# A change to a kernel

A Trainium2 kernel in raw Bass. Each change is traced through the code before it is run; then its result is given, and at the end why.

## The inputs

From the reference program:

~~~python
D_MODEL = 2048
BATCH = 1
SEQ = 256
DEPTH = 2
MIX = D_MODEL
HALF = MIX // 2
HEAD_DIM = 128
N_HEADS = HALF // HEAD_DIM
POOL_WINDOWS = (2, 4, 8, 16)
POOL_GROUPS = len(POOL_WINDOWS)
POOL_GW = HALF // POOL_GROUPS
MOBA_BLOCK = 256
MOBA_TOPK = 3
MOBA_Q_CHUNK = 64
DSA_TOPK_MAX = 256
DSA_IDX_HEADS = 8
DSA_IDX_DIM = 64
DSA_Q_CHUNK = 128
CONV_WIDTH = 31
N_EVEN = (DEPTH + 1) // 2
N_ODD = DEPTH // 2
EVEN_WIDTHS = (HALF, HALF, HALF, HALF, MIX)
EVEN_IN = 4 * HALF + MIX
ODD_WIDTHS = (HALF, HALF, HALF, DSA_IDX_HEADS * DSA_IDX_DIM, DSA_IDX_HEADS, DSA_IDX_DIM, HALF, HALF, MIX)
ODD_IN = 5 * HALF + DSA_IDX_HEADS * DSA_IDX_DIM + DSA_IDX_HEADS + DSA_IDX_DIM + MIX
EPS = 1e-6
NEG_INF = -1e30
kernel_name = 'hybrid_pool_moba_dsa_conformer_trunk'
_drawn_inputs = setup_inputs
def setup_inputs(seed: int = 0) -> dict:
    key = jax.random.key(seed)
    ks = jax.random.split(key, 18)
    f32 = jnp.float32
    def nrm(k, shape, s):
        return jax.random.normal(k, shape, f32) * s
    return {
        'x': nrm(ks[0], (BATCH, SEQ, D_MODEL), 1.0),
        'c': nrm(ks[1], (BATCH, D_MODEL), 1.0),
        'norm_g': 1.0 + nrm(ks[2], (DEPTH, D_MODEL), 0.02),
        'ada_w': nrm(ks[3], (DEPTH, D_MODEL, 3 * D_MODEL), 0.5 * D_MODEL ** -0.5),
        'ada_b': nrm(ks[4], (DEPTH, 3 * D_MODEL), 0.02),
        'w_out': nrm(ks[5], (DEPTH, MIX, D_MODEL), MIX ** -0.5),
        'ev_w_in': nrm(ks[6], (N_EVEN, D_MODEL, EVEN_IN), D_MODEL ** -0.5),
        'pool_w': nrm(ks[7], (N_EVEN, POOL_GROUPS, POOL_GW, POOL_GW), POOL_GW ** -0.5),
        'pool_scale': 1.0 + nrm(ks[8], (N_EVEN, HALF), 0.1),
        'moba_qn': 1.0 + nrm(ks[9], (N_EVEN, HEAD_DIM), 0.02),
        'moba_kn': 1.0 + nrm(ks[10], (N_EVEN, HEAD_DIM), 0.02),
        'od_w_in': nrm(ks[11], (N_ODD, D_MODEL, ODD_IN), D_MODEL ** -0.5),
        'dsa_qn': 1.0 + nrm(ks[12], (N_ODD, HEAD_DIM), 0.02),
        'dsa_kn': 1.0 + nrm(ks[13], (N_ODD, HEAD_DIM), 0.02),
        'conv_w': nrm(ks[14], (N_ODD, CONV_WIDTH, HALF), CONV_WIDTH ** -0.5),
        'conv_b': nrm(ks[15], (N_ODD, HALF), 0.02),
        'conv_ln_g': 1.0 + nrm(ks[16], (N_ODD, HALF), 0.02),
        'conv_ln_b': nrm(ks[17], (N_ODD, HALF), 0.02),
    }
def setup_inputs(seed=0):
    import zlib
    import numpy as np
    out = dict(_drawn_inputs(seed))
    spreads = {}
    factors = {'norm_g': 5.089,
     'ada_b': 2.986,
     'pool_scale': 3.602,
     'moba_qn': 8.0,
     'moba_kn': 8.0,
     'dsa_qn': 8.0,
     'dsa_kn': 8.0,
     'conv_b': 8.0,
     'conv_ln_g': 8.0,
     'conv_ln_b': 8.0}
    for name, (base, spread) in spreads.items():
        noise = np.random.default_rng([zlib.crc32(name.encode()), seed]).standard_normal(out[name].shape)
        drawn = base * np.exp(spread * noise) if base else spread * noise
        out[name] = __import__('jax').numpy.asarray(drawn.astype(out[name].dtype))
    for name, factor in factors.items():
        out[name] = (out[name] * factor).astype(out[name].dtype)
    return out
~~~

## The kernel

This version passes the check below. Parts that the changes do not touch are left out, as marked.

~~~python
from contextlib import ExitStack
import concourse.bass as bass
from concourse import mybir
F32 = mybir.dt.float32
F32R = mybir.dt.float32r
ALU = mybir.AluOpType
ACT = mybir.ActivationFunctionType
AX_X = mybir.AxisListType.X
P = 128
D_MODEL = 2048
SEQ = 256
HALF = D_MODEL // 2
KC = D_MODEL // P
HC = HALF // P
QT = SEQ // P
# ... lines 16 to 19 left out
IDX_HEADS = 8
IDX_DIM = 64
CONV_WIDTH = 31
PAD = CONV_WIDTH - 1
KEYS = P + SEQ
U0, Q0, V0, G0, O0 = 0, 8, 24, 32, 48
AB1, QI1, KW1, Q1, V1, G1, O1 = 64, 80, 84, 85, 101, 109, 125
N_SLABS = 141
AHEAD = 2
K0, K1 = Q0 + 8, Q1 + 8
PIECE = 1024
UNITS = D_MODEL // P
GROUP = 4
# ... lines 33 to 43 stand in the diff
def wide_done(i):
    return 2 * (i + 1) + 4
C_C = 0
C_NORM = C_C + KC
C_ADAB = C_NORM + 2 * KC
C_PSC = C_ADAB + len(PIECES) * HC
C_QK = C_PSC + HC
C_CW = C_QK + 4
C_CB = C_CW + HC * CONV_WIDTH
# ... lines 53 to 58 stand in the diff
    first = 4 * UNITS
    for w0, w1, rate in UNIT_RATES:
# ... lines 61 to 67 left out
    for w0, w1, taps in ((72, 86, 7), (86, 94, 8), (94, 98, 3), (98, 101, 8), (101, 102, 4), (102, 104, 7),
                         (104, 106, 4), (106, 110, 6)):
# ... lines 70 to 75 left out
def build(nc, xT, params, pool_w, w_slabs, ada_units, x1_dram, outT):
    ctx = ExitStack()
    with ctx:
        def sb(name, shape, dt=F32):
            return ctx.enter_context(nc.sbuf_tensor(name, shape, dt))
        def sem(name):
            return ctx.enter_context(nc.semaphore(name))
        raw = sb("raw", [P, 4, 8, P])
# ... lines 84 to 90 stand in the diff
            pre = early.enter_context(nc.sbuf_tensor("pre", [P, RING - 4, PIECE], F32))
        both_g = sb("both_g", [P, KC, 2, SEQ], F32R)
        ghi, glo = both_g[:, :, 0, :], both_g[:, :, 1, :]
        X = sb("X", [P, KC, SEQ])
        V = sb("V", [P, QT, HALF])
        Y = sb("Y", [P, HC, SEQ])
        U = sb("U", [P, HC, PAD + SEQ])
        T = sb("T", [P, 2, SEQ])
        SG = sb("SG", [P, 2, SEQ])
        SP = sb("SP", [P, 2, KEYS])
# ... lines 101 to 105 left out
        ident = sb("ident", [P, P])
        ones = sb("ones", [P, P])
        QI = sb("QI", [P, IDX_HEADS // 2, SEQ])
        KW = sb("KW", [P, SEQ])
        KI = sb("KI", [P, SEQ])
        par = sb("par", [P, N_PAR])
        cact = sb("cact", [P, KC])
# ... lines 113 to 118 stand in the diff
        nm = sb("nm", [P, 2, QT])
        ls = sb("ls", [P, 2, QT])
# ... lines 121 to 128 left out
        psum = [ctx.enter_context(nc.psum_tensor(f"bank{i}", [P, 512], F32)) for i in range(8)]
        Z, S, PT, O, M, XB = psum[0:2], psum[2:4], psum[4], psum[5], psum[6], psum[7]
# ... lines 131 to 137 left out
        x_in = [sem(f"x_in{i}") for i in range(2)]
        raw_in = [sem(f"raw_in{i}") for i in range(4)]
        wide_in = [sem(f"wide_in{i}") for i in range(4)]
        ada_in = [sem(f"ada_in{i}") for i in range(RING)]
        hi_done = sem("hi_done")
        lo_done = sem("lo_done")
# ... lines 144 to 152 stand in the diff
        pool_self = sem("pool_self")
        dve_seq = sem("dve_seq")
# ... lines 155 to 163 left out
        q_read = sem("q_read")
# ... lines 165 to 169 left out
        qk_stat = sem("qk_stat")
# ... lines 171 to 174 left out
        gain_ready = sem("gain_ready")
# ... lines 176 to 182 left out
        pv_done, o_copied = sem("pv_done"), sem("o_copied")
# ... lines 184 to 192 left out
        def run(eng, w0, w1, step):
            with eng.Fori(0, (w1 - w0) // 2) as t:
                step(w0, t)
                step(w0 + 1, t)
            if (w1 - w0) % 2:
                step(w1 - 1, None)
        def now(w, t):
            return w if t is None else w + 2 * t
        def unit_slot(n):
            return n % RING if n < FIRST else n % 4
        def unit_uses(n, t):
            uses = n // RING + 1 if n < FIRST else -(-FIRST // RING) + (n - FIRST) // 4 + 1
            return uses if t is None else uses + t
        def unit_at(n):
            slot = unit_slot(n)
            return ada[:, slot, :] if slot < 4 else pre[:, slot - 4, :]
# ... lines 209 to 213 left out
        def x_written(eng, layer, count):
            last = (O0, O1)[layer] + count - 1
# ... lines 216 to 222 stand in the diff
            return w // 2 if t is None else w // 2 + t
        def wide_tiles(i):
# ... lines 225 to 227 left out
        def load_wide(eng, i):
            if i >= 4:
# ... lines 230 to 237 stand in the diff
                if w >= UNSPLIT + 2:
                    eng.wait_ge(lo_done, 2 * now(w, t) + half + 1)
                elif not half:
                    eng.wait_ge(pe_half, wide_done(w - 4))
# ... lines 242 to 252 left out
        def _(sp):
            sp.sem_inc(lo_done, 4 + 2 * UNSPLIT)
            sp.sem_inc(ada_done, 4)
            sp.dma_start(par[:], params).then_inc(par_in, 16)
            def load_units(n, count, t):
                for u in range(count):
                    unit = n + u if t is None else n + u + 4 * t
                    if n >= FIRST:
                        sp.wait_ge(ada_done, unit + 1)
                    elif unit >= RING:
# ... lines 263 to 301 stand in the diff
                    run(sp, w0, w1, step)
            for j in range(KC - 4, KC):
                w = O1 + j
                sp.wait_ge(z_free[w % 2], w // 2 + 2)
                sp.dma_start(outT[:, j:j + 1, :], X[:, j:j + 1, :]).then_inc(last_store, 16)
            sp.wait_ge(last_store, 4 * 16)
        @block.gpsimd
        def _(pool):
            n = [0]
            def own(ins):
# ... lines 312 to 319 stand in the diff
            pool.affine_select(out=ident[:], in_=ident[:], compare_op=ALU.not_equal, fill=1.0, base=0,
                               pattern=[[-1, P]], channel_multiplier=1).then_inc(const, 1)
            pool.memset(U[:, :, 0:PAD], 0.0).then_inc(const, 1)
            pool.iota(rc[:], pattern=[[1, 16]], base=1, channel_multiplier=0,
                      allow_small_or_imprecise_dtypes=True).then_inc(const, 1)
            for c0, c1, q0 in ((0, P, 0), (P, KEYS, P)):
                own(pool.iota(D[:, c0:c1], pattern=[[1, c1 - c0]], base=-q0, channel_multiplier=-1,
# ... lines 327 to 335 stand in the diff
                own(pool.partition_all_reduce(squared, squared, P, bass.bass_isa.ReduceOp.add))
                for q in range(QT):
                    pool.dma_start(qsum[:, q, w - Q1:w - Q1 + 1], squared[0:1, q * P:(q + 1) * P])\
                        .then_inc(q_sum[w % 2], 16)
            def slopes(layer, heads=range(HC)):
                mask = D if layer == 0 else MK
                for h in heads:
                    a = HC * layer + h
                    if a >= 2:
                        pool.wait_ge(s_added, a - 1)
                    pool.tensor_scalar(DS[:, a % 2, :], mask[:], 2.0 ** -(h + 1), None, ALU.mult)\
                        .then_inc(ds_ready, 1)
# ... lines 348 to 359 left out
            def add_square(j):
# ... lines 361 to 365 left out
                pool.sem_inc(stat_done, 1)
            def store_x(layer, m):
# ... lines 368 to 385 stand in the diff
            for c0, c1, q0 in ((0, P, 0), (P, KEYS, P)):
# ... lines 387 to 404 stand in the diff
                q_stats(w)
            pool.wait_ge(mask_ready, 1)
# ... lines 407 to 418 left out
        def _(act):
# ... lines 420 to 426 left out
            def hi(w, t, halves=(0, 1)):
                for half in halves:
                    slot = half_slot(w, half)
                    act.wait_ge(raw_in[slot], 16 * half_uses(w, half, t))
                    if w >= UNSPLIT + 2:
                        act.wait_ge(pe_half, 2 * now(w, t) + half + 1)
                    act.activation(whi[:, slot], raw[:, slot], ACT.Copy).then_inc(hi_done, 1)
# ... lines 434 to 438 left out
            def square_x(i, j):
                if i >= 2:
                    act.wait_ge(stat_done, i - 1)
                act.activation(T[:, i % 2, :], X[:, j, :], ACT.Square).then_inc(sq_done, 1)
            def full_h(chunks):
                for j in chunks:
                    col = shift_col(0, j)
                    act.wait_ge(xr_done, j + 1)
                    act.activation(X[:, j, :], X[:, j, :], ACT.Identity, bias=mod[:, col:col + 1])\
                       .then_inc(h_done, 1)
                    act.wait_ge(h_done, j + 1)
                    act.activation(hhi[:, j, :], X[:, j, :], ACT.Copy).then_inc(hhi_done, 1)
# ... lines 451 to 456 left out
            def step_qk(w, t, q0, kind, layer):
                hi(w + AHEAD, t)
                evict_qk(w, t, q0, kind, layer)
            def evict_qk(w, t, q0, kind, layer):
                product(w, t)
                gain = qgain[:, layer:layer + 1] if kind == "q" else 1.0
                act.activation(X[:, bass.ds(now(w, t) - q0, 1), :].rearrange("p a t -> p (a t)"),
                               Z[w % 2][:, 0:SEQ], ACT.Copy, scale=gain)
                if layer and w - q0 >= 2:
                    act.wait_ge(q_sum[w % 2], 16 * QT * ((w - q0) // 2))
                act.activation(T[:, w % 2, :], Z[w % 2][:, 0:SEQ], ACT.Square).then_inc(z_free[w % 2], 1)
# ... lines 468 to 504 left out
            def attend(layer, i):
# ... lines 506 to 526 left out
                if 0 <= i + 1 < HC:
                    col = C_QK + 2 * layer + 1
# ... lines 529 to 538 left out
            def pool_evict(g):
                act.wait_ge(pool_mm, g + 1)
                for o in range(2):
                    j = 2 * g + o
                    act.activation(Y[:, j, :], PT[:, o * SEQ:(o + 1) * SEQ], ACT.Copy,
                                   scale=par[:, C_PSC + j:C_PSC + j + 1]).then_inc(pool_out, 1)
# ... lines 545 to 547 left out
            act.activation(ctmp[:], par[:, C_C:C_C + KC], ACT.Exp, scale=-1.0).then_inc(cexp, 1)
            for l in range(2):
                own(act.activation(qgain[:, l:l + 1], par[:, C_QK + 2 * l:C_QK + 2 * l + 1], ACT.Copy,
                                   scale=float(P) ** -0.5))
# ... lines 552 to 593 stand in the diff
                    evict_v(w, V0, 0)
# ... lines 595 to 721 left out
        def _(pe):
# ... lines 723 to 725 left out
            def keep_warm(count, out=PT[:, 0:P]):
                for _ in range(count):
                    mm(out, ones[:], ident[:], start=True, stop=True)
# ... lines 729 to 765 left out
            def wide_chunk(layer, w0, c):
# ... lines 767 to 777 left out
                for s in range(count):
                    half, k = (count * c + s) // 8, (count * c + s) % 8
                    last = mm(wide(s), whi[:, half_slot(w0, half), k, :], hlo[:, c, :], start=False,
# ... lines 781 to 783 left out
            def unsplit_chunk(c):
                pe.wait_ge(h_done, c + 1)
                for s in range(WIDE[0]):
# ... lines 787 to 789 left out
                    last = mm(wide(s), wide_tiles(i)[:, k, :], X[:, c, :], start=(c == 0 and s % 2 == 0),
# ... lines 791 to 793 left out
            def slab_h(w, t):
                slab(w, t, hhi, hlo)
            def slab_g(w, t):
                slab(w, t, ghi, glo)
# ... lines 798 to 802 left out
            def x_stat(i, runtime=None):
                pe.wait_ge(sq_done, (i if runtime is None else runtime) + 1)
                by_token(M, T[:, i % 2, :], i % KC == 0, i % KC == KC - 1).then_inc(stat_done, 1)
            def spread_token(i):
                pe.wait_ge(diag_ready, i + 1)
# ... lines 808 to 835 stand in the diff
                pe.wait_ge(d_ready, g + 1)
# ... lines 837 to 868 left out
            def attend(layer, v0, w):
# ... lines 870 to 900 left out
                if 0 <= i - 2 < HC:
                    a, h = HC * layer + i - 2, i - 2
# ... lines 903 to 909 stand in the diff
                    mm(O[:, P:SEQ], V[:, 1, h * P:(h + 1) * P], PTs[:, a % 2, SEQ:KEYS],
                       start=False, stop=True).then_inc(pv_done, 1)
            def logits(hh):
                c, p0 = hh // 2, IDX_DIM * (hh % 2)
                keys = KW if p0 == 0 else KI
                if hh == 0:
                    pe.wait_ge(z_free[KW1 % 2], KW1 // 2 + 2)
# ... lines 917 to 921 left out
                mm(S[hh % 2][:, 0:P], QI[p0:p0 + IDX_DIM, c, 0:P], keys[p0:p0 + IDX_DIM, 0:P],
# ... lines 923 to 995 stand in the diff
                    slab_h(w, None)
# ... lines 997 to 1025 stand in the diff
            slab_h(85, None)
            pe.wait_ge(z_free[KW1 % 2], KW1 // 2 + 2)
# ... lines 1028 to 1037 left out
            for w in range(V1, 117):
# ... lines 1039 to 1048 left out
                if w == 110:
                    pe.wait_ge(conv_seq, N_TAPS)
                    for j in range(HC):
                        ins = mm(XB[:, 0:SEQ], ones[:], Y[:, j, :], start=(j == 0), stop=(j == HC - 1))
# ... lines 1053 to 1065 stand in the diff
            def seq(ins):
                n[0] += 1
                ins.then_inc(dve_seq, 1)
            def settle():
                dve.wait_ge(dve_seq, n[0])
            def lo(w, t, halves=(0, 1)):
                for half in halves:
                    s = half_slot(w, half)
# ... lines 1074 to 1112 stand in the diff
                scales = mod[:, p * HC + 4 * h0:p * HC + 4 * h1].rearrange("p (h c) -> p h c", c=4)[:, :, 0:2]
                out, gain = (a.rearrange("p (h c) -> p h c", c=2) for a in (
                    hgain[:, j:j + 2 * (h1 - h0)], par[:, col:col + 2 * (h1 - h0)]))
                return dve.scalar_tensor_tensor(out, scales, 1.0, gain, ALU.add, ALU.mult)
            def make_gain(layer, g, h0=0):
                dve.wait_ge(mod_done, H_PIECE[layer][g] + 1)
                gain_cols(layer, g, h0, 2).then_inc(gain_ready, 1)
# ... lines 1120 to 1137 left out
            def token_diag():
                for q in range(QT):
# ... lines 1140 to 1147 stand in the diff
                dve.scalar_tensor_tensor(X[:, j, :], X[:, j, :], hgain[:, j:j + 1], factors,
                                         ALU.mult, ALU.mult).then_inc(xr_done, 1)
            def lower_h(layer, j):
                col = shift_col(layer, j)
# ... lines 1152 to 1200 left out
            def pool_branch(g):
# ... lines 1202 to 1218 left out
                for c in range(2):
                    ins = dve.tensor_tensor(d[:, c, 0:win], src[:, c, 16:16 + win], u[:, c, 16:16 + win],
# ... lines 1221 to 1225 left out
            def attend(layer, i):
                if 0 <= i < HC:
# ... lines 1228 to 1232 left out
                    for q, (c0, c1) in enumerate(((0, P), (P, KEYS))):
                        ins = dve.scalar_tensor_tensor(SP[:, a % 2, c0:c1], S[a % 2][:, c0:c1],
# ... lines 1235 to 1264 left out
            def conv(w):
                for j, k in plan.get(w, ()):
# ... lines 1267 to 1271 left out
                    else:
                        dve.wait_ge(conv_seq, taps[0] - 1)
                        ins = dve.scalar_tensor_tensor(Y[:, j, :], U[:, j, k:k + SEQ], par[:, wcol:wcol + 1],
# ... lines 1275 to 1278 left out
            seq(dve.tensor_scalar(ctmp[:], ctmp[:], 1.0, None, ALU.add))
            settle()
# ... lines 1281 to 1357 stand in the diff
                divide(layer, i - 1)
                if w == v0:
                    if layer:
                        for home in range(2):
                            dve.wait_ge(q_sum[home], 16 * QT * HC // 2)
                    else:
                        dve.wait_ge(qk_stat, HC)
# ... lines 1365 to 1368 left out
                    dve.sem_inc(rr_ready, 1)
# ... lines 1370 to 1372 left out
                if w > g0:
                    split_gated(w - 1, None, g0, layer)
# ... lines 1375 to 1382 stand in the diff
                    plain(w, t)
                    split_gated(w - 1, t, g0, layer)
# ... lines 1385 to 1392 stand in the diff
                    last = w + AHEAD >= N_SLABS
                    if not last:
# ... lines 1395 to 1401 left out
            dve.wait_ge(mod_done, GATE[0] + 1)
            dve.wait_ge(xr_in[0], 16)
            step_o(O0, 0)(48, None)
# ... lines 1405 to 1411 stand in the diff
            dve.wait_ge(mod_done, GATE[0] + 2)
# ... lines 1413 to 1426 left out
            rsqrt(2, QT, M[:, 0:QT], D_MODEL)
# ... lines 1428 to 1434 stand in the diff
            units(64, None)
            make_h(1, range(4, 8))
            lo(66, None)
            units(65, None)
            lo(67, None)
# ... lines 1440 to 1448 stand in the diff
            units(68, None)
# ... lines 1450 to 1535 left out
            split_gated(O1 - 1, None, G1, 1)
# ... lines 1537 to 1547 stand in the diff
                else:
                    step_o(O1, 1)(w0, None)
# ... lines 1550 to 1554 left out
def kernel(**inputs):
# ... lines 1556 to 1561 left out
    def cols(v):
# ... lines 1563 to 1578 left out
    def wide(first):
        return first.transpose(2, 0, 1, 3).reshape(len(first), KC, P, P).transpose(0, 2, 1, 3)
# ... lines 1581 to 1583 left out
    def piece(a, kind, layer, n):
        if kind == "gate":
            return a[layer][..., 2 * D_MODEL + PIECE * n:2 * D_MODEL + PIECE * (n + 1)]
        parts = []
# ... lines 1588 to 1598 stand in the diff
           cols(inputs["dsa_qn"]), cols(inputs["dsa_kn"]),
# ... lines 1600 to 1617 left out
~~~

## The check

Each version is built for the chip and then run in the instruction-level simulator with its race detector on. The run must end, and the outputs must be finite and agree with the reference within bounds. A version can fail by a data race, a semaphore race, a deadlock, NaN or inf, wrong values, a read of memory that it has not written, or a refusal by the build. The simulator fills memory that was never written with NaN and refuses most reads of bytes that still belong to an earlier tile.

## Change 1, to the kernel above

~~~diff
--- before.py
+++ after.py
@@ -33,11 +33,12 @@
 FIRST = 4 * UNITS
 PIECES = [("h", 0, 0), ("h", 0, 1), ("h", 0, 2), ("h", 0, 3), ("h", 1, 0), ("h", 1, 1), ("gate", 0, 0),
           ("gate", 0, 1), ("h", 1, 2), ("h", 1, 3), ("gate", 1, 0), ("gate", 1, 1)]
-UNIT_RATES = ((10, 34, 2), (34, 37, 1), (37, 38, 2), (38, 43, 1), (43, 44, 2), (44, 46, 1), (46, 57, 2),
-              (57, 58, 1), (58, 61, 2), (61, 62, 1), (62, 70, 1), (70, 72, 2), (110, 111, 2), (112, 113, 2), (115, 117, 1), (121, 125, 1), (125, 132, 2))
+UNIT_RATES = ((14, 34, 2), (34, 37, 1), (37, 39, 2), (39, 40, 1), (40, 41, 2), (41, 42, 1), (42, 45, 2), (45, 46, 1),
+              (46, 62, 2), (62, 70, 1), (70, 72, 2), (110, 111, 2), (112, 113, 2), (115, 117, 1), (121, 125, 1),
+              (125, 132, 2))
 H_PIECE = {0: (0, 1, 2, 3), 1: (4, 5, 8, 9)}
 GATE = {0: 6, 1: 10}
-WIDE = (12, 8)
+WIDE = (16, 8)
 UNSPLIT = WIDE[0]
 RING = 12
 TILES = KC
@@ -53,6 +54,12 @@
 C_LG = C_CB + HC
 C_LB = C_LG + HC
 N_PAR = C_LB + HC
+def unit_part(unit):
+    p, u = unit // UNITS, unit % UNITS
+    if unit < FIRST:
+        q = u // 4
+        return HC * p + 4 * (q // 2) + q % 2 + 2 * (u % 2), u % 4 // 2
+    return HC * p + u // 2, u % 2
 def shift_col(layer, j):
     return HC * H_PIECE[layer][j // GROUP] + 4 * (j % GROUP // 2) + 2 + j % 2
 def units_at(w):
@@ -84,7 +91,7 @@
         whi = sb("whi", [P, 4, 8, P], F32R)
         wlo = sb("wlo", [P, 4, 8, P], F32R)
         ada = sb("ada", [P, 4, PIECE])
-        acc = sb("acc", [P, 2, PIECE])
+        crow = sb("crow", [P, D_MODEL])
         hhi = sb("hhi", [P, KC, SEQ], F32R)
         hlo = sb("hlo", [P, KC, SEQ], F32R)
         with ExitStack() as early:
@@ -113,6 +120,7 @@
         tab = sb("tab", [P, 1])
         ctmp = sb("ctmp", [P, KC])
         mod = sb("mod", [P, len(PIECES) * HC])
+        part = sb("part", [P, len(PIECES) * HC])
         hgain = sb("hgain", [P, KC])
         st = sb("st", [P, 5, 2 * KC])
         rr = sb("rr", [P, 2 * KC])
@@ -144,9 +152,7 @@
         pe_half = sem("pe_half")
         z_free = [sem(f"z_free{i}") for i in range(2)]
         ada_done = sem("ada_done")
-        acc_zero = sem("acc_zero")
-        mod_sum = sem("mod_sum")
-        half_sum = sem("half_sum")
+        c_diag, c_mm, c_row = sem("c_diag"), sem("c_mm"), sem("c_row")
         mod_done = sem("mod_done")
         cexp = sem("cexp")
         const = sem("const")
@@ -216,7 +222,13 @@
             for w in (last - 1, last):
                 eng.wait_ge(z_free[w % 2], w // 2 + 2)
         def wide(s):
-            return (Z[0], Z[1], S[0], S[1], PT, XB)[s // 2][:, s % 2 * SEQ:(s % 2 + 1) * SEQ]
+            return (Z[0], Z[1], S[0], S[1], PT, XB, M, O)[s // 2][:, s % 2 * SEQ:(s % 2 + 1) * SEQ]
+        def wide_head(n):
+            return (4, 5, 0, 1, 2, 3, 6, 7)[n]
+        def wide_square(n):
+            return (QI[:, n, :] if n < 4 else T[:, n - 4, :]) if n < 6 else (KW, KI)[n - 6][:]
+        def c_part(k):
+            return U[:, k // 2, PAD + P * (k % 2):PAD + P * (k % 2 + 1)]
         def flat(ap):
             return ap.rearrange("p a t -> p (a t)")
         def bank_uses(w, t):
@@ -230,8 +242,6 @@
                 eng.wait_ge(pe_half, wide_done(i - 4))
             eng.dma_start(wide_tiles(i), w_slabs[i:i + 1].rearrange("a p k n -> p (a k) n"))\
                .then_inc(wide_in[i % 4], 16)
-        def sums(p, j):
-            return M if p < 2 and j >= HC // 2 else O
         def load_slab(eng, w, t):
             for half in range(2):
                 slot = half_slot(w, half)
@@ -263,39 +273,19 @@
                         sp.wait_ge(ada_done, unit - RING + 5)
                     sp.dma_start(unit_at(n + u), ada_units[bass.ds(unit, 1)].rearrange("a p n -> p (a n)"))\
                       .then_inc(ada_in[unit_slot(n + u)], 16)
-            def load_halves(p, first, last):
-                for n in range(first, last):
-                    unit, half, u = UNITS * p + n, n // 8, n % 8
-                    sp.wait_ge(ada_done, unit - RING + 5)
-                    sp.dma_start(unit_at(unit).rearrange("p (a n) -> p a n", a=2),
-                                 ada_units[UNITS * p + 2 * u:UNITS * p + 2 * u + 2, :,
-                                           PIECE // 2 * half:PIECE // 2 * (half + 1)]
-                                 .rearrange("a p n -> p a n")).then_inc(ada_in[unit_slot(unit)], 16)
-            load_units(0, 4, None)
-            for part in range(2):
-                sp.dma_start(X[:, HC * part:HC * (part + 1), :], xT[:, HC * part:HC * (part + 1), :])\
-                  .then_inc(x_in[part], 16)
-            load_units(4, UNITS - 4, None)
-            load_wide(sp, 0)
-            load_units(UNITS, 3, None)
-            load_wide(sp, 1)
-            load_units(UNITS + 3, 4, None)
-            load_wide(sp, 2)
-            load_units(UNITS + 7, 9, None)
-            load_wide(sp, 3)
-            for i, first, last in ((4, 0, 3), (5, 3, 8), (6, 8, 11), (7, 11, 13), (8, 13, 16)):
-                load_halves(2, first, last)
-                load_wide(sp, i)
-            for i, first, last in ((9, 0, 8), (10, 8, 12), (11, 12, 16)):
-                load_units(3 * UNITS + first, last - first, None)
-                load_wide(sp, i)
+            for half in range(2):
+                sp.dma_start(X[:, HC * half:HC * (half + 1), :], xT[:, HC * half:HC * (half + 1), :])\
+                  .then_inc(x_in[half], 16)
+            for c in range(KC):
+                load_units(4 * c, 4, None)
+                load_wide(sp, c)
             def step(w, t):
                 load_slab(sp, w + AHEAD, t)
                 load_units(*units_at(w), t)
-            for w0, w1 in ((10, 14), (14, 22), (22, 34), (34, 48), (48, 62), (62, 72),
+            for w0, w1 in ((14, 22), (22, 34), (34, 48), (48, 62), (62, 72),
                            (72, 91), (91, 99), (99, 110), (110, 125), (125, 131),
                            (131, 132), (132, N_SLABS - AHEAD)):
-                if w0 in (10, 34, 48, 62, 110, 131):
+                if w0 in (34, 48, 62, 110, 131):
                     for w in range(w0, w1):
                         step(w, None)
                 else:
@@ -312,8 +302,6 @@
                 n[0] += 1
                 ins.then_inc(pool_self, 1)
                 pool.wait_ge(pool_self, n[0])
-            pool.memset(acc[:, 0, :], 0.0).then_inc(acc_zero, 1)
-            pool.memset(acc[:, 1, :], 0.0).then_inc(acc_zero, 1)
             pool.memset(tab[:], 1.0).then_inc(const, 1)
             pool.memset(ones[:], 1.0).then_inc(const, 1)
             own(pool.memset(ident[:], 0.0))
@@ -327,9 +315,6 @@
                               allow_small_or_imprecise_dtypes=True))
                 own(pool.affine_select(out=D[:, c0:c1], in_=D[:, c0:c1], compare_op=ALU.is_ge, fill=-BIG,
                                        base=q0, pattern=[[-1, c1 - c0]], channel_multiplier=1))
-            def clear(piece):
-                pool.wait_ge(mod_sum, piece - 1)
-                pool.memset(acc[:, piece % 2, :], 0.0).then_inc(acc_zero, 1)
             def q_stats(w):
                 squared = T[:, w % 2, :]
                 pool.wait_ge(z_free[w % 2], w // 2 + 2)
@@ -368,18 +353,11 @@
                 x_written(pool, layer, 4 * (m + 1))
                 pool.dma_start((x1_dram if layer == 0 else outT)[:, 4 * m:4 * m + 4, :],
                                X[:, 4 * m:4 * m + 4, :]).then_inc(store[m], 16)
-            clear(2)
-            clear(3)
-            clear(4)
-            clear(5)
             pool.wait_ge(pe_half, wide_done(UNSPLIT - 2))
             pool.dma_start(PW, pool_w).then_inc(pw_in, 16)
-            clear(6)
             load_x(0, 0)
             load_x(0, 1)
-            slopes(0, range(0, 2))
-            clear(7)
-            slopes(0, range(2, HC))
+            slopes(0)
             load_x(0, 2)
             load_x(0, 3)
             own(pool.memset(PTs[:, 0, :], 0.0))
@@ -387,18 +365,14 @@
                 pool.affine_select(out=PTs[:, 0, c0:c1], in_=PTs[:, 0, c0:c1], compare_op=ALU.is_ge,
                                    fill=NEG_INF, base=q0, pattern=[[-1, c1 - c0]],
                                    channel_multiplier=1).then_inc(cm_ready, 1)
-            clear(8)
             pool.wait_ge(pt_done, HC)
             add_square(0)
             add_square(1)
-            clear(9)
             for m in range(3):
                 for j in range(4 * m + 2, 4 * m + 6):
                     add_square(j)
                 store_x(0, m)
-            clear(10)
             store_x(0, 3)
-            clear(11)
             pool.wait_ge(z_free[KW1 % 2], KW1 // 2 + 2)
             pool.dma_start(KI[IDX_DIM:2 * IDX_DIM, :], KW[0:IDX_DIM, :]).then_inc(ki_in, 16)
             for w in range(Q1, K1):
@@ -552,42 +526,45 @@
             act.activation(lnh[:], par[:, C_LG:C_LG + 2 * HC], ACT.Copy, scale=0.5).then_inc(act_seq, 1)
             n[0] += 1
             act.wait_ge(const, 1)
+            act.wait_ge(x_in[0], 16)
+            square_x(0, 0)
+            square_x(1, 1)
+            for b in range(4):
+                act.wait_ge(c_mm, b + 1)
+                act.activation(crow[:, 512 * b:512 * (b + 1)], (Z[0], Z[1], S[0], S[1])[b][:], ACT.Copy)\
+                   .then_inc(c_row, 1)
             warm(ACT.Sqrt)
-            for j in range(KC):
-                if j % HC == 0:
-                    act.wait_ge(x_in[j // HC], 16)
+            for j in range(2, KC):
+                if j == HC:
+                    act.wait_ge(x_in[1], 16)
                 square_x(j, j)
             root(0, QT)
             act.wait_ge(spread, 1)
             act.activation(DS[:, 0, 0:SEQ], XB[:, 0:SEQ], ACT.Copy).then_inc(r_copied, 1)
-            full_h(range(0, 14))
-            hi(12, None)
-            full_h(range(14, KC))
-            act.wait_ge(pe_half, 2 * WIDE[0] + 4)
+            full_h(range(KC))
+            hi(UNSPLIT, None)
+            act.wait_ge(pe_half, wide_done(UNSPLIT - 1))
             act.wait_ge(hlo_done, KC)
-            for s in range(8):
+            def evict_u(s):
                 read = act.activation(U[:, s, PAD:PAD + SEQ], wide(s), ACT.Copy)
                 if s < 4:
-                    read.then_inc(z_free[s // 2], 3)
+                    read.then_inc(z_free[s // 2], UNSPLIT // 4)
                 else:
                     read.then_inc(s_read, 1)
-                if s == 1:
-                    hi(13, None)
-            for i in range(4):
+            for s in range(4):
+                evict_u(s)
+            hi(UNSPLIT + 1, None)
+            for s in range(4, 8):
+                evict_u(s)
+            for n in range(HC):
+                i = wide_head(n)
                 act.activation(X[:, i, :], wide(8 + i), ACT.Copy, scale=qgain[:, 0:1])
-                act.activation((T, SG)[i // 2][:, i % 2, :], wide(8 + i), ACT.Square).then_inc(q_read, 1)
-            hi(14, None)
-            act.wait_ge(qk_stat, 4)
-            evict_qk(12, None, Q0, "q", 0)
-            step_qk(13, None, Q0, "q", 0)
-            step_qk(14, None, Q0, "q", 0)
-            pool_evict(0)
-            step_qk(15, None, Q0, "q", 0)
+                act.activation(wide_square(n), wide(8 + i), ACT.Square).then_inc(q_read, 1)
             for w in range(K0, V0):
                 hi(w + AHEAD, None)
                 evict_k(w, K0)
-                if w < K0 + 2:
-                    pool_evict(w - K0 + 1)
+                if w in (17, 19, 21):
+                    pool_evict((w - 17) // 2)
             for w in range(V0, G0 + 5):
                 hi(w + AHEAD, None)
                 if w < G0:
@@ -808,28 +785,14 @@
                 for q in range(QT):
                     ins = mm(XB[:, q * P:(q + 1) * P], ones[:], KD[:, q, :], start=True, stop=True)
                 ins.then_inc(spread, 1)
-            def reduce_part(p, j, half=False):
-                if j == 0 and not half:
-                    pe.wait_ge(ada_done, UNITS * (p + 1) + 4)
-                    if p >= 1:
-                        pe.wait_ge(mod_done, p)
-                    if p >= 6:
-                        pe.wait_ge(o_copied, HC if p < 10 else 2 * HC)
-                ins = mm(sums(p, j)[:, j:j + 1], acc[:, p % 2, j * P:(j + 1) * P], ones[:, 0:1], start=True, stop=True)
-                if j == HC - 1:
-                    ins.then_inc(mod_sum, 1)
-                return ins
-            def reduce_piece(p):
-                for j in range(HC):
-                    reduce_part(p, j)
-            def with_piece(p):
-                return lambda c: c < HC and reduce_part(p, c)
-            def qk_stats(w, t, q0):
-                pe.wait_ge(z_free[w % 2], bank_uses(w, t) + 2)
-                for q in range(QT):
-                    ins = mm(M[:, bass.ds(q * KC + now(w, t) - q0, 1)], T[:, w % 2, q * P:(q + 1) * P],
-                             ones[:, 0:1], start=True, stop=True)
-                ins.then_inc(qk_stat, 1)
+            def wide_stats(first, last):
+                pe.wait_ge(q_read, last)
+                for n in range(first, last):
+                    i = wide_head(n)
+                    for q in range(QT):
+                        ins = mm(M[:, q * KC + i:q * KC + i + 1], wide_square(n)[:, q * P:(q + 1) * P],
+                                 ones[:, 0:1], start=True, stop=True)
+                    ins.then_inc(qk_stat, 1)
             def pool_product(g):
                 if g == 0:
                     pe.wait_ge(pw_in, 16)
@@ -903,7 +866,6 @@
                     pe.wait_ge(pt_copied, a + 1)
                     b = (v0 + h // 2) % 2
                     pe.wait_ge(z_free[b], (v0 + 1 - b) // 2 + 1 + 2 * (h // 4 + 1))
-                    pe.wait_ge(mod_done, 6 if layer == 0 else 10)
                     if a:
                         pe.wait_ge(o_copied, a)
                     mm(O[:, 0:SEQ], V[:, 0, h * P:(h + 1) * P], PTs[:, a % 2, 0:SEQ], start=True, stop=False)
@@ -923,73 +885,27 @@
                    start=True, stop=True)
                 mm(S[hh % 2][:, P:KEYS], QI[p0:p0 + IDX_DIM, c, P:SEQ], keys[p0:p0 + IDX_DIM, :],
                    start=True, stop=True).then_inc(logit, 1)
-            pe.wait_ge(const, 3)
+            for b in range(4):
+                pe.wait_ge(c_diag, 4 * (b + 1))
+                for k in range(4):
+                    ins = mm((Z[0], Z[1], S[0], S[1])[b][:, P * k:P * (k + 1)], ones[:], c_part(4 * b + k),
+                             start=True, stop=True)
+                ins.then_inc(c_mm, 1)
             for i in range(KC):
                 x_stat(i)
             spread_token(0)
-            def warm_until(units, last):
-                for u in range(units, last + 1):
-                    pe.wait_ge(ada_done, u + 4)
-                    keep_warm(4, O[:, SEQ:SEQ + P])
-            halved = (2, 3)
-            def reduce_half(p, half):
-                pe.wait_ge(ada_done, UNITS * p + 8 * (half + 1) + 4 if p in halved else UNITS * (p + 1) + 4)
-                if not half and p:
-                    pe.wait_ge(mod_done, p)
-                for j in range(4 * half, 4 * half + 4):
-                    ins = reduce_part(p, j, half=True)
-                if not half:
-                    ins.then_inc(half_sum, 1)
-            for c in range(12):
-                p = c // GROUP
-                if c % GROUP == 0 and p not in halved:
-                    if p:
-                        warm_until(UNITS + 13, UNITS + 15)
-                    else:
-                        warm_until(11, 15)
-                    reduce_half(p, 0)
-                    reduce_half(p, 1)
-                if c % GROUP == GROUP - 1 and p + 1 in halved:
-                    reduce_half(p + 1, 0)
-                if c % GROUP == 1 and p in halved:
-                    reduce_half(p, 1)
+            keep_warm(10)
+            for c in range(KC):
                 unsplit_chunk(c)
-            unsplit_chunk(12)
-            unsplit_chunk(13)
-            pe.wait_ge(ada_done, UNITS * 4 + 4)
-            for j in range(4, HC):
-                reduce_part(3, j)
-            keep_warm(6, M[:, 0:P])
-            unsplit_chunk(14)
-            unsplit_chunk(15)
-            def slab_stat(q0):
-                def step(w, t):
-                    slab_h(w, t)
-                    qk_stats(w - 1, t, q0)
-                return step
-            slab_h(12, None)
-            for i in range(4):
-                pe.wait_ge(q_read, i + 1)
-                for q in range(QT):
-                    ins = mm(M[:, q * KC + i:q * KC + i + 1], (T, SG)[i // 2][:, i % 2, q * P:(q + 1) * P],
-                             ones[:, 0:1], start=True, stop=True)
-                ins.then_inc(qk_stat, 1)
-            slab_h(13, None)
-            qk_stats(12, None, Q0)
-            slab_stat(Q0)(14, None)
-            pool_product(0)
-            slab_stat(Q0)(15, None)
             for w in range(K0, V0):
                 slab_v(w, K0, keys=True)
-                if w == K0:
-                    qk_stats(w - 1, None, Q0)
-                if w < K0 + 2:
-                    pool_product(w - K0 + 1)
-                if w == 20:
-                    reduce_piece(4)
+                if w == 17:
+                    wide_stats(0, 4)
+                if w == 18:
+                    wide_stats(4, HC)
+                if w in (17, 19, 21):
+                    pool_product((w - 17) // 2)
             for w in range(V0, G0 + 5):
-                if w == V0 + 4:
-                    reduce_piece(5)
                 if w < G0:
                     slab_v(w, V0)
                 else:
@@ -997,29 +913,20 @@
                 if w == V0:
                     pool_product(3)
                 attend(0, V0, w)
-            run(pe, 37, 42, slab_h)
-            slab(42, None, hhi, hlo, between=with_piece(6))
-            run(pe, 43, O0, slab_h)
+            run(pe, 37, O0, slab_h)
             pe.wait_ge(glo_done, KC - 2)
             slab(48, None, ghi, glo, KC)
-            slab_g(49, None)
-            slab(50, None, ghi, glo, between=with_piece(7))
-            run(pe, 51, AB1, slab_g)
+            run(pe, 49, AB1, slab_g)
             pe.wait_ge(stat_done, 2 * KC - 2)
             by_token(M, squares, True, False)
             x_stat(2 * KC - 2)
-            for j in range(4):
-                reduce_part(8, j)
+            keep_warm(3)
             x_stat(2 * KC - 1)
-            for j in range(4, HC):
-                reduce_part(8, j)
-            keep_warm(4)
+            keep_warm(7)
             spread_token(1)
             keep_warm(6)
             pe.wait_ge(s_added, HC)
             for c in range(KC):
-                if c == 2 * GROUP:
-                    reduce_piece(9)
                 wide_chunk(1, AB1, c)
             run(pe, AB1 + WIDE[1], KW1, slab_h)
             slab_h(KW1, None)
@@ -1053,13 +960,10 @@
                     ins.then_inc(mean_mm, 1)
                 if w == 114:
                     spread_token(2)
-            run(pe, 117, 124, slab_h)
-            slab(124, None, hhi, hlo, between=with_piece(10))
+            run(pe, 117, O1, slab_h)
             pe.wait_ge(glo_done, 2 * KC - 2)
             slab_both(125, None, 2 * KC)
-            run(pe, 126, 133, slab_both)
-            slab_both(133, None, between=with_piece(11))
-            run(pe, 134, N_SLABS, slab_both)
+            run(pe, 126, N_SLABS, slab_both)
         @block.vector
         def _(dve):
             n = [0]
@@ -1074,39 +978,38 @@
                     dve.wait_ge(hi_done, 2 * now(w, t) + half + 1)
                     dve.tensor_tensor(wlo[:, s], raw[:, s], whi[:, s].bitcast(F32), ALU.subtract)\
                         .then_inc(lo_done, 1)
-            def add_units(first, count, t):
-                for u in range(count):
-                    unit = first + u if t is None else first + u + 4 * t
-                    p = first // UNITS
-                    k = unit - UNITS * p
-                    dve.wait_ge(ada_in[unit_slot(first + u)], 16 * unit_uses(first + u, t))
-                    dve.wait_ge(ada_done, unit + 4)
-                    dve.scalar_tensor_tensor(acc[:, p % 2, :], unit_at(first + u), cact[:, bass.ds(k, 1)],
-                                             acc[:, p % 2, :], ALU.mult, ALU.add).then_inc(ada_done, 1)
+            def multiply(unit):
+                col, half = unit_part(unit)
+                data = unit_at(unit)
+                dve.wait_ge(ada_in[unit_slot(unit)], 16 * unit_uses(unit, None))
+                dve.scalar_tensor_tensor(data, data, 1.0, crow[:, PIECE * half:PIECE * (half + 1)], ALU.mult, ALU.mult,
+                                         accum_out=(mod, part)[half][:, col:col + 1]).then_inc(ada_done, 1)
+            def finish(p):
+                cols = slice(HC * p, HC * (p + 1))
+                dve.wait_ge(ada_done, UNITS * (p + 1) + 4)
+                seq(dve.tensor_tensor(mod[:, cols], mod[:, cols], part[:, cols], ALU.add))
+                settle()
+                dve.tensor_tensor(mod[:, cols], mod[:, cols], par[:, C_ADAB + HC * p:C_ADAB + HC * (p + 1)], ALU.add)\
+                   .then_inc(mod_done, 1)
             def units(w, t):
                 first, count = units_at(w)
-                if count:
-                    if t is None and first % UNITS == 0:
-                        dve.wait_ge(acc_zero, first // UNITS + 1)
-                    add_units(first, count, t)
-            def half_units(first, count):
-                for unit in range(first, first + count):
-                    u, p, half = unit % UNITS, unit // UNITS, PIECE // 2
-                    out = acc[:, p % 2, PIECE // 2 * (u // 8):PIECE // 2 * (u // 8 + 1)]
-                    k = 2 * (u % 8)
-                    dve.wait_ge(ada_in[unit_slot(unit)], 16 * unit_uses(unit, None))
-                    dve.wait_ge(ada_done, unit + 4)
-                    seq(dve.scalar_tensor_tensor(out, unit_at(unit)[:, 0:half], cact[:, k:k + 1], out,
-                                                 ALU.mult, ALU.add))
-                    settle()
-                    dve.scalar_tensor_tensor(out, unit_at(unit)[:, half:], cact[:, k + 1:k + 2], out,
-                                             ALU.mult, ALU.add).then_inc(ada_done, 1)
-            def keep_cols(p, c0, c1):
-                return dve.tensor_tensor(mod[:, p * HC + c0:p * HC + c1], sums(p, c0)[:, c0:c1],
-                                         par[:, C_ADAB + p * HC + c0:C_ADAB + p * HC + c1], ALU.add)
-            def keep_piece(p, first=0):
-                dve.wait_ge(mod_sum, p + 1)
-                keep_cols(p, first, HC).then_inc(mod_done, 1)
+                for unit in range(first, first + count) if count else ():
+                    multiply(unit)
+                    if unit % UNITS == UNITS - 1:
+                        finish(unit // UNITS)
+            def finish_chunk(j):
+                p, q = j // GROUP, j % GROUP
+                col = HC * p + 4 * (q // 2) + q % 2
+                both, b_cols = slice(col, col + 3, 2), slice(C_ADAB + col, C_ADAB + col + 3, 2)
+                dve.wait_ge(ada_done, 4 * (j + 1) + 4)
+                seq(dve.tensor_tensor(mod[:, both], mod[:, both], part[:, both], ALU.add))
+                settle()
+                seq(dve.tensor_tensor(mod[:, both], mod[:, both], par[:, b_cols], ALU.add))
+                settle()
+                seq(dve.scalar_tensor_tensor(hgain[:, j:j + 1], mod[:, col:col + 1], 1.0,
+                                             par[:, C_NORM + j:C_NORM + j + 1], ALU.add, ALU.mult))
+                settle()
+                norm_x(0, j)
             def gain_cols(layer, g, h0, h1):
                 p, j = H_PIECE[layer][g], GROUP * g + 2 * h0
                 col = C_NORM + KC * layer + j
@@ -1140,8 +1043,8 @@
                     ins = dve.tensor_scalar(KD[:, q, :], ident[:], rr[:, q:q + 1], None, ALU.mult)
                 ins.then_inc(diag_ready, 1)
             def norm_x(layer, j):
-                if layer or j % GROUP >= 2:
-                    dve.wait_ge(gain_ready, 4 * layer + j // GROUP + 1)
+                if layer:
+                    dve.wait_ge(gain_ready, j // GROUP + 1)
                 if layer and j % 4 == 0:
                     dve.wait_ge(store[j // 4], 16)
                 factors = (DS[:, 0, 0:SEQ], XB[:, 0:SEQ])[layer]
@@ -1281,77 +1184,54 @@
             seq(dve.reciprocal(ctmp[:], ctmp[:]))
             settle()
             seq(dve.tensor_tensor(cact[:], ctmp[:], par[:, C_C:C_C + KC], ALU.mult))
+            settle()
+            dve.wait_ge(const, 3)
+            for k in range(KC):
+                dve.tensor_scalar(c_part(k), ident[:], cact[:, k:k + 1], None, ALU.mult).then_inc(c_diag, 1)
             dve.wait_ge(const, 5)
             seq(dve.reciprocal(rc[:], rc[:]))
-            settle()
-            def first_half(p):
-                dve.wait_ge(half_sum, p + 1)
-                seq(keep_cols(p, 0, 4))
-                settle()
-                seq(gain_cols(0, p, 0, 1))
-                settle()
-                norm_x(0, GROUP * p)
-                norm_x(0, GROUP * p + 1)
-            def second_half(p):
-                keep_piece(p, first=4)
-                make_gain(0, p, h0=1)
-                norm_x(0, GROUP * p + 2)
-                norm_x(0, GROUP * p + 3)
-            dve.wait_ge(acc_zero, 1)
-            add_units(0, 11, None)
+            dve.wait_ge(c_row, 2)
+            multiply(0)
+            multiply(1)
+            dve.wait_ge(c_row, 4)
+            for unit in range(2, 11):
+                multiply(unit)
             dve.wait_ge(stat_done, KC)
             rsqrt(0, QT, M[:, 0:QT], D_MODEL)
             token_diag()
-            add_units(11, 5, None)
+            multiply(11)
             dve.wait_ge(r_copied, 1)
-            first_half(0)
-            second_half(0)
-            dve.wait_ge(acc_zero, 2)
-            add_units(UNITS, 16, None)
-            dve.wait_ge(acc_zero, 3)
-            first_half(1)
-            second_half(1)
-            half_units(2 * UNITS, 8)
-            half_units(2 * UNITS + 8, 1)
-            first_half(2)
-            half_units(2 * UNITS + 9, 7)
-            dve.wait_ge(acc_zero, 4)
-            half_units(48, 1)
-            second_half(2)
-            half_units(49, 7)
-            half_units(56, 1)
-            for j in range(6):
+            for j in range(3):
+                finish_chunk(j)
+            for j in range(3, KC):
+                for unit in range(4 * j, 4 * j + 4):
+                    multiply(unit)
+                finish_chunk(j)
+                lower_h(0, j - 3)
+            dve.sem_inc(mod_done, 4)
+            for j in range(KC - 3, KC):
                 lower_h(0, j)
-            first_half(3)
-            half_units(57, 7)
-            second_half(3)
-            for j in range(6, 14):
-                lower_h(0, j)
-            lower_h(0, 14)
-            lower_h(0, 15)
             def plain(w, t):
                 lo(w + AHEAD, t, (0,))
                 units(w, t)
                 lo(w + AHEAD, t, (1,))
-            plain(10, None)
-            plain(11, None)
-            plain(12, None)
+            plain(14, None)
+            plain(15, None)
+            plain(16, None)
             dve.wait_ge(z_free[0], WIDE[0] // 2 + 1)
             pool_branch(0)
-            plain(13, None)
+            plain(17, None)
+            plain(18, None)
             dve.wait_ge(z_free[1], WIDE[0] // 2 + 1)
             pool_branch(1)
-            run(dve, 14, 16, plain)
-            plain(16, None)
+            plain(19, None)
+            plain(20, None)
             dve.wait_ge(s_read, 4)
             pool_branch(2)
-            plain(17, None)
+            plain(21, None)
             pool_branch(3)
-            dve.wait_ge(acc_zero, 6)
-            run(dve, 18, 20, plain)
-            run(dve, 20, 22, plain)
-            keep_piece(4)
-            run(dve, 22, V0, plain)
+            plain(22, None)
+            plain(23, None)
             def attention_step(w, v0, g0, layer, more=None):
                 i = w - v0 - 3
                 lo(w + AHEAD, None, (0,))
@@ -1375,8 +1255,6 @@
                 if w >= g0:
                     gate(w, None, g0, layer)
             for w in range(V0, G0 + 5):
-                if w == V0 + 5:
-                    keep_piece(5)
                 attention_step(w, V0, G0, 0)
             def step_g(g0, layer):
                 def step(w, t):
@@ -1385,8 +1263,6 @@
                     gate(w, t, g0, layer)
                 return step
             for w in range(37, O0):
-                if w == 43:
-                    keep_piece(6)
                 step_g(G0, 0)(w, None)
             def step_o(o0, layer):
                 def step(w, t):
@@ -1405,7 +1281,6 @@
             step_o(O0, 0)(49, None)
             step_o(O0, 0)(50, None)
             step_o(O0, 0)(51, None)
-            keep_piece(7)
             dve.wait_ge(xr_in[1], 16)
             for w in range(52, 56):
                 step_o(O0, 0)(w, None)
@@ -1428,7 +1303,6 @@
             token_diag()
             dve.wait_ge(spread, 2)
             make_h(1, range(0, 4))
-            keep_piece(8)
             make_gain(1, 2)
             lo(65, None, (1,))
             units(63, None)
@@ -1440,9 +1314,8 @@
             units(66, None)
             make_h(1, range(8, 12))
             lo(68, None)
-            keep_piece(9)
+            units(67, None)
             make_gain(1, 3)
-            units(67, None)
             lo(69, None)
             make_h(1, range(12, 14))
             lo(70, None)
@@ -1537,11 +1410,8 @@
             for half in range(2):
                 w0 = O1 + HC * half
                 dve.wait_ge(xr_in[2 * half], 32)
-                if not half:
-                    keep_piece(10)
                 if half:
                     lo(w0 + AHEAD, None)
-                    keep_piece(11)
                 dve.wait_ge(mod_done, GATE[1] + half + 1)
                 if half:
                     add_x(w0, None, O1, 1)
@@ -1588,11 +1458,12 @@
         for at in (GROUP * P * n, GROUP * P * n + 2 * P):
             parts += [a[layer][..., D_MODEL + at:D_MODEL + at + 2 * P], a[layer][..., at:at + 2 * P]]
         return np.concatenate(parts, axis=-1)
-    def two_rows(units):
-        return units.reshape(UNITS // 2, 2, P, 2, PIECE // 2).transpose(3, 0, 2, 1, 4).reshape(UNITS, P, PIECE)
-    pieces = [piece(inputs["ada_w"], *which).reshape(UNITS, P, PIECE) for which in PIECES]
-    pieces[3] = two_rows(pieces[3])
-    ada_units = np.concatenate(pieces)
+    def by_chunk(w):
+        return w.reshape(2, PIECE, 2, 2, 2, P).transpose(2, 4, 0, 3, 5, 1).reshape(UNITS, P, PIECE)
+    def by_column(w):
+        return w.reshape(2, PIECE, HC, P).transpose(2, 0, 3, 1).reshape(UNITS, P, PIECE)
+    pieces = [piece(inputs["ada_w"], *which).reshape(D_MODEL, PIECE) for which in PIECES]
+    ada_units = np.concatenate([(by_chunk if i < 4 else by_column)(w) for i, w in enumerate(pieces)])
     params = np.concatenate(
         [cols(inputs["c"]), cols(inputs["norm_g"])] + [cols(piece(inputs["ada_b"], *which)) for which in PIECES]
         + [cols(inputs["pool_scale"]), cols(inputs["moba_qn"]), cols(inputs["moba_kn"]),
~~~

### Trace

1. The diff, in order.
   - `UNIT_RATES` is rewritten, `WIDE` goes from (12, 8) to (16, 8), and `UNSPLIT` from 12 to 16.
   - `unit_part` is new. `acc` becomes `crow`, and `part` is new.
   - `acc_zero`, `mod_sum` and `half_sum` go. `c_diag`, `c_mm` and `c_row` come.
   - `wide` gains M and O. `wide_head`, `wide_square` and `c_part` are new.
   - SP: four units then one wide tile, sixteen times; the slab loop starts at 14.
   - Pool: all `clear` calls go, and `slopes(0)` runs in one piece.
   - ACT: evicts `crow`, eight U tiles and eight q heads.
   - PE: builds the c row, and the `reduce_*` functions go.
   - DVE: `multiply`, `finish` and `finish_chunk` replace the accumulation; the `keep_piece` calls go.
   - Host: units are re-laid out per output column.

2. The c row. `dve.wait_ge(const, 3)` covers `ones` and `ident`. Sixteen `tensor_scalar` writes fill `c_part(k)`, from U column 30 on, disjoint from Pool's memset of `U[:, :, 0:PAD]`. PE waits `c_diag` 4, 8, 12, 16 and writes `ones.T @ diag(cact)`, so every partition holds `cact`. The four matmuls per bank use disjoint columns, each with `start=True`; nothing accumulates, so clearing the bits is harmless. ACT waits `c_mm` b+1 and copies 512 columns. Does PE overwrite Z[0] before ACT has read it? `unsplit_chunk(0)` waits `h_done` 1, which ACT raises after all four copies, and the Trainium skill states that ACT's queue is strict FIFO. Closed.

3. `multiply(unit)`. For units 0 and 1, `unit_part` gives u%4//2 = 0, so `crow[:, 0:1024]` is read after `c_row` 2. Unit 2 gives half 1, after `c_row` 4. Columns: units 0..3 give (0,0), (2,0), (0,1), (2,1), and `finish_chunk(0)` adds columns 0 and 2. Unit 4 has q=1, column 1. Chunk 15 uses p=3, q=3, col = 24+4+1 = 29, and 31. The first four pieces line up with `shift_col`: 8·3+4+2+1 = 31. The dependent reads wait on `ada_done` or `settle()`. The host's `by_chunk` order (block pair, in-pair, half, shift) matches the column order. Closed.

4. Space and operands. `crow` is 2048·4 = 8192 bytes, as `acc` was. `part` adds 96·4 = 384 bytes. `multiply` has SBUF inputs and an SBUF accumulator column, all from partition 0. Nothing here is illegal under the Trainium skill.

5. The wide product. Sixteen outputs take eight banks. x statistics in M are read by `rsqrt` before `xr_done` 1, hence before `h_done` 1 and chunk 0. XB is copied by ACT (`r_copied`) before `full_h`. `z_free[0]` gains 4+4 where it gained 3+3, and `pool_branch(0)` waits 16//2+1 = 9; the old wait was 7, so the shift by 2 is consistent. `load_slab(18)` waits `lo_done` 37: SP adds 4+32 = 36 and the first half of `lo(16)` makes 37. `hi(18)` waits `pe_half` 37, one above `wide_done(15)` = 36. Closed.

6. Reuse of M and PT. ACT evicts heads in the order 4,5,0,1,2,3,6,7, so M (wide 12, 13) is free after n=1 and PT (8, 9) after n=3. `wide_stats(0, 4)` waits `q_read` 4 before it writes M, and `pool_product(0)` follows it. Closed. `wide_square` 4 and 5 sit in T until the stats at w=18; whether `evict_k(16)` writes T lies in lines left out.

7. `slopes(0)` writes `DS[:, 0, :]`. Does `norm_x(0, 15)`, which reads `DS[:, 0, 0:SEQ]`, come first? The printed wait, `wide_done(14)`, implies only chunk 14. The old `clear(6)` waited for `mod_sum` 5, which covered it. Now only the waits inside `load_x` can, and those are left out. Open, neither shown nor excluded.

8. Unit ring. Unit 64 on SP waits `ada_done` 65, that is unit 60 multiplied (4+61); both use slot 0. Unit 63 waits 56, that is unit 51, slot 3. `unit_uses(64)` = 6+0+1 = 7, after the six uses 0, 12, …, 60. Closed.

9. Does `units_at` deliver every unit? There are 12 pieces of 16 units, 192. The prologue on both SP and DVE covers 0..63, so the table must deliver 128.
   - Old: 24·2 = 48, +3 = 51, +2 = 53, +5 = 58, +2 = 60, +2 = 62, +22 = 84, +1 = 85, +6 = 91, +1 = 92, +8 = 100, +4 = 104, then 2+2+2+4+14 = 24: 128 exactly.
   - New: 20·2 = 40, +3 = 43, +4 = 47, +1 = 48, +2 = 50, +1 = 51, +6 = 57, +1 = 58, +32 = 90, +8 = 98, +4 = 102, then the unchanged 24: 126.

   So the last unit is 64+126−1 = 189. The start value `first = 4 * UNITS` is printed, and the old table's exact 128 confirms the reading of rate times width.

10. Consequence per piece. Before w=68 the running count is 64+90+6 = 160, so unit 159 is multiplied at w=67; that agrees with `units(67, None)` moving ahead of `make_gain(1, 3)`. After w=71 it is 166; 110 gives 168, 112 gives 170, 115 and 116 give 172, and 121..124 give 176. `finish(10)` therefore runs at w=124, on unit 175. Then w=125..131 give 176..189. The condition `unit % UNITS == UNITS - 1` needs unit 191 for piece 11, and no w produces it.

11. Who waits for piece 11? `dve.sem_inc(mod_done, 4)` stands for pieces 0..3, and `finish(4)` to `finish(10)` add 7, making 11. In the last loop, half 0 waits `GATE[1] + 0 + 1` = 11 and passes. Half 1 waits `GATE[1] + 1 + 1` = 12. The old twelfth increment came from `keep_piece(11)`, which is removed. The only printed replacement is `finish` inside `units`, and DVE itself is the engine that waits, so nothing can raise it later. DVE stops before slab 133 is gated into X.

12. The rest of the chain. With DVE stopped, the last output chunks are not written, and SP's waits on `z_free` before storing `outT` chunks 12..15 cannot be met. The run does not end.

13. Weighing. The shortage of two units is certain on every schedule: 190 multiplied against 192, `mod_done` 11 against a wait of 12. The DS write in step 7 is a possible race that would be met earlier, but its deciding waits are left out. The forecast is a hang on the DVE's last `mod_done` wait.

Verdict before the run: it deadlocks (chance of passing: 5 in 100).

### Result

The version failed with a data race.

~~~text
RaceCondition: Single-core race (core 0)
WRITE(raw) without proper synchronization with prior op WRITE(raw) that updates raw_in0 to 16, but this WRITE only waited on raw_in0 >= 0. Both are SDMA packets (numbered per (queue, engine) ring, over the whole run, in the order their producers registered them): prior is packets on HWDGE queue of SP (qSPDynamicHW) engines 0,1,2,3,4,5,6,7,8,9,10,11,12,13,14,15 (#83 on engine 0); current is packets on HWDGE queue of SP (qSPDynamicHW) engines 0,1,2,3,4,5,6,7,8,9,10,11,12,13,14,15 (#91 on engine 0): same ring (engine 0), but no packet from #83 up to (not including) #91 carries DMB or WB, and a bi [cut]
Prior Instruction I-215 :  SP DMACopy out=[dt.float32@raw_set:[[4096, 128], [512, 2], [1, 512]], R64[SP_bcreg0_lo:SP_bcreg0_hi]] in=[dt.float32@w_slabs_set:R[SP_tmp_213][[2048, 128], [262144, 2], [1, 512]], R64[SP_bcreg0_lo:SP_bcreg0_hi]] queue=qSPDynamicHW mode=Copy oob_is_err=True cce_op=AluOpType.bypass single_packet=False ant_dge_precooked=True  update:S[raw_in0]+=16
Current Instruction I-215 :  SP DMACopy out=[dt.float32@raw_set:[[4096, 128], [512, 2], [1, 512]], R64[SP_bcreg0_lo:SP_bcreg0_hi]] in=[dt.float32@w_slabs_set:R[SP_tmp_213][[2048, 128], [262144, 2], [1, 512]], R64[SP_bcreg0_lo:SP_bcreg0_hi]] queue=qSPDynamicHW mode=Copy oob_is_err=True cce_op=AluOpType.bypass single_packet=False ant_dge_precooked=True  update:S[raw_in0]+=16
~~~

## Trying a fix

The message, cut at its end, shows one SP copy, I-215, writing a raw slot twice: packets #83 and #91, with the second waiting only for raw_in0 >= 0. `load_slab` picks its wait from the static w. `(14, 22)` is a `Fori`, as before, whose bodies carry w = 16 and 17, now below UNSPLIT + 2 = 18, so every iteration waits for pe_half, even for slabs 18 to 23. `UNSPLIT` going from 12 to 16, with `(14, 22)` left a `Fori`, set it off. Slabs 16 and 17 must stand outside the loop, so that it begins at slab 18 and waits for `lo_done`. A hidden fault is mended too: the two missing units of steps 9 to 11, put where DVE and SP are both unrolled; and the possibly unguarded DS write of step 7 gets a wait.

~~~diff
--- before.py
+++ after.py
@@ -34,5 +34,5 @@
 PIECES = [("h", 0, 0), ("h", 0, 1), ("h", 0, 2), ("h", 0, 3), ("h", 1, 0), ("h", 1, 1), ("gate", 0, 0),
           ("gate", 0, 1), ("h", 1, 2), ("h", 1, 3), ("gate", 1, 0), ("gate", 1, 1)]
-UNIT_RATES = ((14, 34, 2), (34, 37, 1), (37, 39, 2), (39, 40, 1), (40, 41, 2), (41, 42, 1), (42, 45, 2), (45, 46, 1),
+UNIT_RATES = ((14, 34, 2), (34, 37, 1), (37, 45, 2), (45, 46, 1),
               (46, 62, 2), (62, 70, 1), (70, 72, 2), (110, 111, 2), (112, 113, 2), (115, 117, 1), (121, 125, 1),
               (125, 132, 2))
@@ -283,8 +283,8 @@
                 load_slab(sp, w + AHEAD, t)
                 load_units(*units_at(w), t)
-            for w0, w1 in ((14, 22), (22, 34), (34, 48), (48, 62), (62, 72),
+            for w0, w1 in ((14, 16), (16, 22), (22, 34), (34, 48), (48, 62), (62, 72),
                            (72, 91), (91, 99), (99, 110), (110, 125), (125, 131),
                            (131, 132), (132, N_SLABS - AHEAD)):
-                if w0 in (34, 48, 62, 110, 131):
+                if w0 in (14, 34, 48, 62, 110, 131):
                     for w in range(w0, w1):
                         step(w, None)
@@ -358,4 +358,5 @@
             load_x(0, 0)
             load_x(0, 1)
+            pool.wait_ge(xr_done, KC)
             slopes(0)
             load_x(0, 2)
~~~

SP's loop now starts at slab 18, where each raw reload waits for `lo_done`. The rates add up to 128, so unit 191 is multiplied at w=131 and `finish(11)` raises `mod_done` to 12 before the second half waits for it. Pool's wait for `xr_done` needs only DVE's sixteen normalisations, so it closes no cycle. The risk lies in left-out lines: a DVE loop calling `units` with a runtime index, or `T` rewritten before `wide_stats` reads it. A pass is somewhat more likely than not. Chance of passing: 62 in 100.

The patched version passed the check.

The run confirms the loop split and the unit total together, though neither was run alone, nor was the patched version run on a chip. The message's "only" covers `raw_in0`: that copy had also waited for `pe_half` 30.

The patch cures both faults and keeps the change. `pool.wait_ge(xr_done, KC)` rests on a guess at the waits in `load_x`. The first write of `slopes(0)` goes to `DS[:, 0, :]`, which `norm_x(0, 15)` reads, so that order is needed. What the printed lines do not show is whether the waits in `load_x` already give it, in which case the new wait is redundant.

## Why change 1 failed

A branch in Python is settled once, by the index with which the loop body is built; only values computed from `t`, as `now(w, t)` is, advance from trip to trip. Here the chosen branch holds the constant `wide_done(12)` = 30, which is already met on the first trip. The unit loads between wait only for older `multiply` results, which are no fence for `raw`.

The need for a wait comes from the message, and the Trainium skill agrees: two DMAs through one engine are not ordered.

On a chip. Results could be wrong too, since slab 18 may also overwrite data that `hi` or `lo` has yet to read.

In the first kernel `UNSPLIT` was 12 and (10, 14) was unrolled, so the first `Fori` had w = 16 ≥ 14.

The second fault has its own rule: `finish` for a piece runs only when that piece's last unit is multiplied, so the rates must add up to the 128 units that follow the first four pieces.

The trace in hindsight. Step 5 went wrong: "`load_slab(18)` waits `lo_done` 37" and then "Closed". It took slab 18 as a static index. The printed `run` and the removal of 10 from the unrolled list, with 14 not put in its place, were there to be read; step 1 noted only that the loop starts at 14.

Steps 9 to 11 recount correctly. Their shortage is real in the code, but no run showed the hang: the race came first, and the patched version delivers all 128 units. Step 13 weighed the certain late hang only against step 7's open question, while the trips of the earlier slab loop were never run by hand.

Step 7's question about `DS` cannot be closed from the printed waits. The patched version puts a wait in front of `slopes(0)`, so its pass does not show whether the left-out waits already sufficed.

To carry over. When a change moves a threshold or the start of a runtime loop, evaluate every Python `if` in the body with the index the loop is built from, then check that the wait it selects still orders the accesses of the second and later trips. A constant count that the first trip has already met, on a semaphore that only rises, adds no order on a later trip, so any order that is needed there must come from something else, such as another wait or an explicit drain.
